# A change to a kernel

A Trainium2 kernel in raw Bass. Each change is traced through the code before it is run; then its result is given, and at the end why.

## The inputs

From the reference program:

~~~python
D_MODEL = 1024
BATCH = 1
SEQ = 256
DEPTH = 1
HEAD_DIM = 64
MOBA_HEADS = 8
MOBA_WIDTH = MOBA_HEADS * HEAD_DIM
MOBA_BLOCK = 256
MOBA_TOPK = 3
MOBA_Q_CHUNK = 16
DIFF_HEADS = 4
DIFF_QK_DIM = HEAD_DIM
DIFF_V_DIM = 2 * HEAD_DIM
DIFF_WIDTH = DIFF_HEADS * DIFF_V_DIM
MIX_WIDTH = MOBA_WIDTH + DIFF_WIDTH
IN_SPLITS = (MOBA_WIDTH, MOBA_WIDTH, MOBA_WIDTH,
             DIFF_HEADS * 2 * DIFF_QK_DIM, DIFF_HEADS * 2 * DIFF_QK_DIM, DIFF_WIDTH)
IN_COLS = sum(IN_SPLITS)
ATTN_Q_BLOCK = 128
ROPE_THETA = 10000.0
EPS = 1e-6
NEG_INF = -1e30
PEER_HEADS = 8
PEER_NKEYS = 128
PEER_EXPERTS = PEER_NKEYS * PEER_NKEYS
PEER_DK = 256
PEER_HALF = PEER_DK // 2
PEER_TOPK = 16
PEER_TOK_CHUNK = 128
MEM_LEN = 256
N_BRANCH = 3
MIX_W = D_MODEL // 2
CONV_K = 3
SB_HEADS = 8
SB_HEAD_DIM = MIX_W // SB_HEADS
SB_BLOCK = 128
RET_HEADS = 4
RET_HEAD_DIM = MIX_W // RET_HEADS
RET_CHUNK = 128
XA_HEADS = 4
XA_HEAD_DIM = D_MODEL // XA_HEADS
D_FF = 4 * D_MODEL
ROPE_BASE = 10000.0
def setup_inputs(seed=0):
    out = dict(first_inputs(seed))
    for name, value in second_inputs(seed + 1).items():
        if name != "x":
            out[name + "_2"] = value
    return out
def setup_inputs(seed=0):
    import zlib
    import numpy as np
    out = dict(_drawn_inputs(seed))
    spreads = {}
    factors = {'attn_norm': 3.49,
     'q_norm_moba': 6.968,
     'k_norm_moba': 8.0,
     'q_norm_diff': 8.0,
     'k_norm_diff': 8.0,
     'lambda_k1': 183.936,
     'lambda_q2': 7.039,
     'lambda_k2': 8.0,
     'moba_out_gain': 7.491,
     'diff_out_gain': 8.0,
     'ffn_norm': 8.0,
     'norm_mix_g_2': 3.257,
     'b_gate_2': 8.0,
     'conv_b_2': 7.764,
     'ret_norm_g_2': 8.0,
     'norm_xa_g_2': 8.0,
     'norm_mem_g_2': 8.0,
     'norm_mlp_g_2': 16.607,
     'final_g_2': 21.632,
     'lambda_q1': 64.0}
    for name, (base, spread) in spreads.items():
        noise = np.random.default_rng([zlib.crc32(name.encode()), seed]).standard_normal(out[name].shape)
        drawn = base * np.exp(spread * noise) if base else spread * noise
        out[name] = __import__('jax').numpy.asarray(drawn.astype(out[name].dtype))
    for name, factor in factors.items():
        out[name] = (out[name] * factor).astype(out[name].dtype)
    return out
~~~

## The kernel

This version passes the check below. Parts that the changes do not touch are left out, as marked.

~~~python
from contextlib import ExitStack
import numpy as np
import concourse.bass as bass
from concourse import mybir
F32 = mybir.dt.float32
F32R = mybir.dt.float32r
U32 = mybir.dt.uint32
ALU = mybir.AluOpType
ACT = mybir.ActivationFunctionType
AX = mybir.AxisListType.X
P = 128
D = 1024
KT = D // P
T = 256
TT = T // P
# ... lines 16 to 18 left out
RING = 4
CHUNK = 1024
SC = 384
PEER_H, PEER_K, NKEY = 8, 16, 128
EXPERTS = NKEY * NKEY
UNITS = TT * PEER_H
SLOTS = UNITS * PEER_K
BATCH = 4
GATHERS = 13
# ... lines 28 to 38 stand in the diff
for _h in range(2, PEER_H):
    QUERY_ORDER += [("query", _h), ("sub", _h - 1)]
QUERY_ORDER.append(("sub", PEER_H - 1))
STREAM = [("w_in", 24), ("xk", 8), ("xv0", 4), ("w_out", 8), ("query", 16), ("xv1", 4),
          ("in_nat", 20), ("in_sqk", 8), ("in_conv", 12), ("in_gate", 24), ("branch", 12), ("w_o", 8),
          ("xq", 8), ("xo", 8), ("mlp_up", 32), ("mlp_down", 32)]
FIRST = {}
# ... lines 46 to 69 left out
LAST = {_name: FIRST[_name] + _n - 1 for _name, _n in STREAM}
BEFORE = {"ffn": "w_out", "mix": "xv1", "xa": "w_o", "mlp": "xo", "final": "mlp_down"}
HALVES = {"mix": [(0, 0), (1, 0), (0, 1), (1, 1)]}
for _name in ("ffn", "xa", "mlp", "final"):
    HALVES[_name] = [(0, 0), (0, 1), (1, 0), (1, 1)]
NORMS = ["attn", "mem", "ffn", "mix", "xa", "mlp", "final"]
# ... lines 76 to 78 left out
def plan():
    order = []
    def add(key, chunk=None):
        order.append((key, chunk))
    def norm(name):
        for g in range(4):
            add((name, "hT", g))
    def natural(name, n_cols, kc, first):
        for n in range(n_cols):
            for t in range(TT):
                early = name in BEFORE.values() and n == n_cols - 1 and t == 0
                add((name, n, t), None if early else first + (n + 1) * kc - 1)
# ... lines 91 to 93 left out
    norm("attn")
    natural("w_in", 6, 4, FIRST["w_in"])
    norm("mem")
    for g in range(4):
        for half in range(2):
            add(("qkT", g, half))
    for step in range(12 + 4):
        for keys, _, _ in memory_work(step):
# ... lines 102 to 117 stand in the diff
    for kind, h in QUERY_ORDER:
        add((kind, h), FIRST["query"] + 2 * h + 1 if kind == "query" else None)
    for half in range(2):
        add(("y", 0, half))
    for key, chunk in values(1):
        add(key, chunk)
    for half in range(2):
        add(("y", 1, half))
    norm("mix")
# ... lines 127 to 165 left out
    norm("mlp")
# ... lines 167 to 175 left out
def sums_before(name, t):
    count = sum(len(HALVES.get(m, "tt")) for m in NORMS[:NORMS.index(name)])
    if name not in HALVES:
        return count + t + 1
# ... lines 180 to 186 stand in the diff
    return [([((name, n), FIRST[name] + 2 * n + 1)] if name == "xk" else values(n), name, n)
            for (name, n), at_step in MEMORY_STEPS.items() if at_step == step]
def split_order():
    keys = []
    for name in ("attn", "mem", "mixT", "ffn", "mix", "reT", "sbT", "xa", "xo_h", "mlp"):
# ... lines 192 to 198 stand in the diff
    with ExitStack() as ctx:
        sems = {}
        def S(name):
            if name not in sems:
                sems[name] = ctx.enter_context(nc.semaphore(name))
            return sems[name]
# ... lines 205 to 213 left out
        ring = tensor("ring", [RING, CHUNK])
# ... lines 215 to 219 left out
        xs = tensor("x_res", [TT, D])
# ... lines 221 to 235 left out
        def A(off, n):
            return arena[:, off:off + n]
# ... lines 238 to 249 left out
        rstd = {m: stats(TT) for m in NORMS}
# ... lines 251 to 253 left out
        hT_1 = [(first_hT[:, 0, k, :], first_hT[:, 1, k, :]) for k in range(KT)]
        hT_of = {m: hT_1 if m == "ffn" else hT for m in NORMS}
        xn = tiles(A(0, 2048))
# ... lines 257 to 263 left out
        pT = A(22784, 12 * SC).rearrange("p (m n) -> p m n", m=12)
        att = tiles(A(27392, 2048))
# ... lines 266 to 269 left out
        hd_ss = [stats(16) for _ in range(4)]
        hd_rs = [stats(16) for _ in range(4)]
        nmax, psums, prec = stats(32), stats(32), stats(32)
# ... lines 273 to 279 stand in the diff
        top_s = A(14336, 32).rearrange("p (w n) -> p w n", w=2)
        top_u = A(14368, 32).bitcast(U32).rearrange("p (w n) -> p w n", w=2)
        top_f = A(14400, 32).rearrange("p (w n) -> p w n", w=2)
# ... lines 283 to 290 left out
        best_s = A(15360, 256).rearrange("p (u n) -> p u n", u=UNITS)
# ... lines 292 to 294 left out
        neg_best, gsum, grec = stats(UNITS), stats(UNITS), stats(UNITS)
# ... lines 296 to 342 left out
        def wait_evacuated(eng, key):
            n = at[key][0]
            eng.wait_ge(bank_evacuated[n % 8], n // 8 + 1)
        def used_by(eng, slot):
# ... lines 347 to 349 left out
            elif slot < EARLY:
                eng.wait_ge(S("row_added"), slot + 1)
            else:
                eng.wait_ge(S("slot_used"), slot - EARLY - slot // n_tile + 1)
        class Own:
            def __init__(self, eng, name):
                self.eng, self.sem, self.n = eng, S(name), 0
            def mark(self, ins):
                ins.then_inc(self.sem, 1)
                self.n += 1
            def sync(self):
                if self.n:
                    self.eng.wait_ge(self.sem, self.n)
            def link(self, ins):
                self.mark(ins)
                self.sync()
# ... lines 366 to 371 left out
        ADDED = {"ffn": "w_out", "mix": "y", "xa": "w_o", "mlp": "xo", "final": "mlp_down"}
        seq = {m: i for i, m in enumerate(NORMS)}
# ... lines 374 to 377 left out
        def _(sp):
            for t in range(TT):
                sp.dma_start(xs[:, t, :], x_in[:, t, :]).then_inc(S(f"x_loaded{t}"), 16)
# ... lines 381 to 384 left out
            with sp.Fori(1, N_CHUNKS // RING) as it:
                for s in range(RING):
                    sp.wait_ge(S("lo_made"), it * RING + (s - RING + 1))
                    sp.dma_start(ring[:, s, :], stream[it * RING + s]).then_inc(slot_loaded[s], 16)
# ... lines 389 to 393 left out
        def _(pe):
# ... lines 395 to 438 left out
            def turn(key, parts):
                bank = open_bank(pe, key)
                for i, part in enumerate(parts):
                    mm = pe.transpose(bank[:, i * P:(i + 1) * P], part, ident)
                mm.then_inc(result_done, 1)
            def norm(name, src):
                four = [open_bank(pe, (name, "hT", g)) for g in range(4)]
                for t in range(TT):
                    if name in UNSCALED:
                        for key, tile, _ in nat_keys(ADDED[name]):
                            if tile == t:
                                wait_evacuated(pe, key)
                    else:
                        pe.wait_ge(S("xn_ready"), 2 * scaled_seq[name] + t + 1)
                    for g in range(4):
                        for i in range(2):
                            k = 2 * g + i
                            mm = pe.transpose(four[g][:, i * T + t * P:i * T + (t + 1) * P],
                                              src[:, t, k * P:(k + 1) * P], ident)
                        if t == TT - 1:
                            mm.then_inc(result_done, 1)
# ... lines 460 to 469 left out
            norm("mem", memn)
            for g in range(4):
                pe.wait_ge(S("roped"), g + 1)
                for half in range(2):
                    turn(("qkT", g, half), [proj1[g][:, t, p * P:(p + 1) * P]
                                            for p in (2 * half, 2 * half + 1) for t in range(TT)])
            def score(m):
# ... lines 477 to 482 left out
                          start=True, stop=True)
                pe.matmul(bank[:, P:SC], qkT[q][r:r + 64, pair, P:T], qkT[k][r:r + 64, pair, 0:T],
# ... lines 485 to 491 stand in the diff
                turn(("pT", u), [pm[:, m, i * P:(i + 1) * P] for i in range(3)])
            def attend(key, probs, v, w):
# ... lines 494 to 501 left out
            def memory(step):
                for _, name, n in memory_work(step):
                    if name == "xk":
                        transposed(name, n)
                    else:
                        natural(name, 4, n, h_, FIRST[f"xv{n}"] - 4 * n)
            for g in range(4):
                normed("mem")(g)
# ... lines 510 to 528 stand in the diff
            norm("ffn", xs)
            pe.wait_ge(S("subk_loaded"), 16)
            def sub_scores(h):
# ... lines 532 to 539 left out
            for kind, h in QUERY_ORDER:
                if kind == "query":
                    transposed("query", h, normed("ffn") if h == 0 else None, h_1)
                else:
                    sub_scores(h)
            for t in range(TT):
# ... lines 546 to 548 left out
                for i in range(first, n_tile):
# ... lines 550 to 552 left out
                    pe.wait_ge(S("diag_made"), slot - EARLY + 1)
# ... lines 554 to 626 left out
            for n in range(3):
                if n:
                    for g in range(2):
                        wait_evacuated(pe, (("sbT", "reT")[n - 1], g))
# ... lines 631 to 680 left out
        def _(act):
            own = Own(act, "act_own")
            made = [0]
            def hi_parts(last):
                while made[0] <= min(last, N_CHUNKS - 1):
                    c = made[0]
                    act.wait_ge(slot_loaded[c % RING], 16 * (c // RING + 1))
                    if c >= RING:
                        act.wait_ge(chunk_done, c - RING + 1)
# ... lines 690 to 695 left out
            def copy_out(key, dst, scale=1.0, n=512, last=True, src=None):
                hi_before(key)
                bank = take(act, key)
                ins = nc.scalar.activation(dst, bank[:, 0:n] if src is None else src(bank), ACT.Copy, scale=scale)
                if last:
                    ins.then_inc(evac_sem(key), 1)
            def split_hi(key, dsts, gains=None):
                hi_before(key)
                bank = take(act, key)
                for i, dst in enumerate(dsts):
                    ins = nc.scalar.activation(dst[0], bank[:, i * T:(i + 1) * T], ACT.Copy,
                                               scale=1.0 if gains is None else gains[i])
                ins.then_inc(S("split_hi"), 1)
            def sumsq(name, src, junk, of=range(TT)):
# ... lines 710 to 718 left out
                for i, (n, t) in enumerate(SUMS[name]):
# ... lines 720 to 725 left out
                    cols = slice(512 * n, 512 * n + 512)
                    nc.scalar.activation(junk[:, t, cols], src[:, t, cols], ACT.Square,
                                         accum_out=ss[name][:, n, t:t + 1]).then_inc(S("sumsq"), 1)
            def sub_out(h):
                hi_before(("sub", h))
                act.wait_ge(S("rstd"), 2 * seq["ffn"] + TT)
                bank = take(act, ("sub", h))
                for t in range(TT):
                    ins = nc.scalar.activation(scores[:, h, t, :, :], bank[:, 256 * t:256 * t + 256], ACT.Copy,
                                               scale=rstd["ffn"][:, t:t + 1])
                ins.then_inc(evac_sem(("sub", h)), 1)
            def norm_out(name, gcol):
                for g in range(4):
                    ks = (2 * g, 2 * g + 1)
# ... lines 740 to 744 left out
            for n in range(6):
                for t in range(TT):
                    hi_before(("w_in", n, t))
                    bank = take(act, ("w_in", n, t))
                    if n < 4:
                        nc.scalar.activation(sq1[n][:, t * 512:(t + 1) * 512], bank[:, :], ACT.Square)\
# ... lines 751 to 758 left out
                    sumsq("mem", mem, memn)
            norm_out("mem", con("g_mem"))
            for g in range(4):
# ... lines 762 to 768 stand in the diff
                                     accum_out=psums[:, 2 * m + 1:2 * m + 2]).then_inc(S("exps"), 1)
            def park(keys, name, n):
                for i, (key, _) in enumerate(keys):
                    piece = n if name == "xk" else 4 + 2 * i + n
                    place = stage[n if name == "xk" else 4 + 2 * n + i]
                    copy_out(key, place)
                    wait_evacuated(act, key)
                    act.dma_start(kv_park[:, piece, :], place).then_inc(S("kv_parked"), 16)
# ... lines 777 to 801 stand in the diff
            sumsq("ffn", xs, xn, (0,))
            norm_out("ffn", con("g_ffn"))
            sumsq("ffn", xs, xn, (1,))
            def gate_exps(u):
                act.wait_ge(S("gate_args"), u + 1)
                nc.scalar.activation(gates[:, 16 * u:16 * u + 16], best_s[:, u, :], ACT.Exp,
                                     bias=neg_best[:, u:u + 1], accum_out=gsum[:, u:u + 1])\
                  .then_inc(S("gate_exps"), 1)
            def weights(slot, count):
                act.wait_ge(S("dots"), slot + count)
# ... lines 812 to 819 stand in the diff
                for ins in weights(slot, count):
                    own.mark(ins)
                own.sync()
                for i in range(slot, slot + count):
                    if i >= EARLY + DIAGS:
# ... lines 825 to 827 left out
            for kind, h in QUERY_ORDER:
                if kind == "query":
                    if h >= 2:
                        wait_evacuated(act, ("sub", h - 2))
# ... lines 832 to 849 stand in the diff
                        hi_parts(LAST["xv1"] + RING)
                    if slot < SLOTS - BATCH:
                        weigh(slot)
                    else:
                        for i, count in LAST_BATCHES:
                            weigh(i, count)
                    if b == 3 and u + 2 < UNITS:
                        gate_exps(u + 2)
                    if u == PEER_H and b == 3:
                        sumsq("mix", xs, xn, (0,))
            sumsq("mix", xs, xn, (1,))
# ... lines 861 to 880 left out
            def sigmoid_gate(c):
                hi_before(("in_gate", c))
                bank = take(act, ("in_gate", c))
                for i in range(2):
                    j = 2 * c + i
                    ins = nc.scalar.activation(gate[:, j // KT, j % KT, :], bank[:, i * T:(i + 1) * T], ACT.Sigmoid,
                                               bias=con("b_gate")[:, j:j + 1])
                ins.then_inc(evac_sem(("in_gate", c)), 1)
# ... lines 889 to 903 left out
            for g in range(2):
                ks = (2 * g, 2 * g + 1)
# ... lines 906 to 916 left out
            for h in range(4):
# ... lines 918 to 920 left out
                for t in range(TT):
                    i = 2 * h + t
                    ins = nc.scalar.activation(xp[:, h, t, :], bank[:, t * T:(t + 1) * T], ACT.Exp,
                                               bias=xmax[:, i:i + 1], scale=score_scale[:, t:t + 1], accum_out=xsum[:, i:i + 1])
                ins.then_inc(evac_sem(("xs", h)), 1)
# ... lines 926 to 945 left out
        def _(pool):
            own = Own(pool, "pool_own")
            def rsqrt(dst, src, inv_n, done):
                own.link(nc.gpsimd.tensor_scalar(dst, src, inv_n, EPS, ALU.mult, ALU.add))
                w = dst.shape[1]
                nc.gpsimd.tensor_tensor(dst, dst, minus_half[:, 0:w], ALU.pow).then_inc(done, 1)
            def norm_tile(name, t):
                pool.wait_ge(S("sumsq"), sums_before(name, t))
                dst, first = rstd[name][:, t:t + 1], ss[name][:, 0, t:t + 1]
                if name in HALVES:
                    own.link(nc.gpsimd.tensor_scalar(first, first, 1.0 / D, EPS, ALU.mult, ALU.add))
                    own.link(nc.gpsimd.tensor_scalar(dst, ss[name][:, 1, t:t + 1], 1.0 / D, first, ALU.mult, ALU.add))
                else:
                    own.link(nc.gpsimd.tensor_scalar(dst, first, 1.0 / D, EPS, ALU.mult, ALU.add))
                nc.gpsimd.tensor_tensor(dst, dst, minus_half[:, 0:1], ALU.pow).then_inc(S("rstd"), 1)
            def norm(name):
                if name in BEFORE:
                    lo_parts(LAST[BEFORE[name]] + (RING if name in UNSCALED else 0))
                norm_tile(name, 0)
                if name in BEFORE:
                    lo_parts(LAST[BEFORE[name]] + RING - 2)
                norm_tile(name, 1)
# ... lines 968 to 972 left out
            def lo_parts(last):
                last = min(last, N_CHUNKS - 1)
                while made[0] <= last:
                    loops = (last + 1 - made[0]) // RING
                    if made[0] % RING == 0 and loops > 1 and made[0] > max(DVE_CHUNKS):
                        with pool.Fori(made[0] // RING, made[0] // RING + loops) as it:
                            for s in range(RING):
                                lo_part(s, it * RING + s)
                        made[0] += RING * loops
                    elif made[0] in DVE_CHUNKS:
                        pool.wait_ge(S("lo_by_dve"), DVE_CHUNKS.index(made[0]) + 1)
                        i = DVE_CHUNKS.index(made[0])
                        nc.gpsimd.memset(lo_mark[:, i:i + 1], 0.0).then_inc(S("lo_made"), 1)
                        made[0] += 1
                    else:
                        lo_part(made[0] % RING, made[0])
                        made[0] += 1
            own.link(nc.gpsimd.memset(minus_half, -0.5))
            norm("attn")
            for g in range(4):
                lo_parts(FIRST["w_in"] + 4 * (g + 1) - 1 + RING + 1)
                pool.wait_ge(S("head_sums"), g + 1)
                rsqrt(hd_rs[g], hd_ss[g], 1.0 / 64, S("head_rstd"))
# ... lines 996 to 1005 stand in the diff
                pool.wait_ge(S("experts_ready"), u + 1)
                if EARLIER[slot] is not None:
                    used_by(pool, EARLIER[slot])
                elif b >= 11:
                    pool.wait_ge(chunk_done, LAST["xv1"] + 1)
# ... lines 1011 to 1016 left out
            for slot in range(SLOTS):
                if slot in LO_AT:
                    lo_parts(FIRST["query"] + LO_AT[slot])
                if slot == VALUES_AT + 3 * PEER_K:
                    lo_parts(LAST["xv1"] + RING)
# ... lines 1022 to 1031 left out
        def _(dve):
            own = Own(dve, "dve_own")
            v = nc.vector
            def split_lo(key, dsts, gains=None):
                bank = take(dve, key)
                dve.wait_ge(S("split_hi"), split_at[key])
                for i, dst in enumerate(dsts):
                    b = bank[:, i * T:(i + 1) * T]
                    if gains is None:
                        ins = v.tensor_tensor(dst[1], b, dst[0].bitcast(F32), ALU.subtract)
                    else:
                        ins = v.scalar_tensor_tensor(dst[1], b, gains[i], dst[0].bitcast(F32), ALU.mult, ALU.subtract)
                ins.then_inc(evac_sem(key), 1)
            def scaled(name, t, src, dst):
                dve.wait_ge(S("rstd"), 2 * seq[name] + t + 1)
                v.tensor_scalar(dst[:, t, :], src[:, t, :], rstd[name][:, t:t + 1], None, ALU.mult)\
                 .then_inc(S("xn_ready"), 1)
            def norm_low(name, gcol):
                for g in range(4):
                    ks = (2 * g, 2 * g + 1)
                    split_lo((name, "hT", g), [hT_of[name][k] for k in ks], [gcol[:, k:k + 1] for k in ks])
            def norm(name, src, dst, gcol):
                for t in range(TT):
                    scaled(name, t, src, dst)
                norm_low(name, gcol)
            def add(key, t, cols):
                bank = take(dve, key)
                if key[0] == "mlp_down":
                    v.scalar_tensor_tensor(xs[:, t, cols], bank[:, :], hidden_scale[:, t:t + 1], xs[:, t, cols],
                                           ALU.mult, ALU.add).then_inc(evac_sem(key), 1)
                    return
                v.tensor_tensor(xs[:, t, cols], xs[:, t, cols], bank[:, :], ALU.add).then_inc(evac_sem(key), 1)
            def add_and_scale(name, finish):
                keys = {(cols.start // 512, t): (key, t, cols) for key, t, cols in nat_keys(ADDED[name])}
                for i, part in enumerate(HALVES[name]):
                    add(*keys[part])
                    if finish and all(p in HALVES[name][:i + 1] for p in ((0, part[1]), (1, part[1]))):
                        for n in range(2):
                            wait_evacuated(dve, keys[n, part[1]][0])
# ... lines 1071 to 1100 left out
            v.tensor_scalar(ghead[:, 4:8], con("g_heads")[:, 4:8], 1.0 - LAMBDA_INIT, None, ALU.mult)\
             .then_inc(S("head_gain"), 1)
            low_part(DVE_CHUNKS[1])
            for g in range(4):
# ... lines 1105 to 1110 left out
                for t in range(TT):
# ... lines 1112 to 1118 left out
                    own.mark(v.tensor_tensor(o1, qt, cg.unsqueeze(1).to_broadcast([P, nh, w, 64]), ALU.mult))
                    own.mark(v.tensor_tensor(o2[:, :, :, 0:32], qt[:, :, :, 32:64],
                                             sg[:, :, 0:32].unsqueeze(1).to_broadcast([P, nh, w, 32]), ALU.mult))
                    v.tensor_tensor(o2[:, :, :, 32:64], qt[:, :, :, 0:32],
                                    sg[:, :, 32:64].unsqueeze(1).to_broadcast([P, nh, w, 32]), ALU.mult)\
# ... lines 1124 to 1127 left out
                own.link(v.tensor_tensor(qn, t1, t2, ALU.add))
                dve.wait_ge(S("head_rstd"), g + 1)
                v.tensor_tensor(pg.rearrange("p (h n) -> p h n", n=64), qn.rearrange("p (h n) -> p h n", n=64),
                                hd_rs[g].unsqueeze(2).to_broadcast([P, 16, 64]), ALU.mult).then_inc(S("roped"), 1)
            dve.wait_ge(S("lam_exp"), 1)
            own.link(v.tensor_tensor(lam[:, 4:5], lam[:, 3:4], lam[:, 2:3], ALU.subtract))
            own.link(v.tensor_scalar(lam[:, 5:6], lam[:, 4:5], -LAMBDA_INIT, None, ALU.add))
# ... lines 1135 to 1143 stand in the diff
                        wait_evacuated(dve, ("score", m))
                        v.tensor_reduce(nmax[:, 2 * m:2 * m + 1], pm[:, m, 0:P], AX, ALU.max, negate=True)
# ... lines 1146 to 1155 stand in the diff
                                                 lam[:, 5:6], None, ALU.mult))
                        for t, cols in ((0, slice(0, P)), (1, slice(P, SC))):
                            own.mark(v.tensor_scalar(pm[:, a, cols], pm[:, a, cols],
                                                     prec[:, 2 * a + t:2 * a + t + 1], None, ALU.mult))
                        own.sync()
                        for t, cols in ((0, slice(0, P)), (1, slice(P, SC))):
                            ins = v.scalar_tensor_tensor(pm[:, a, cols], pm[:, a + 1, cols],
# ... lines 1163 to 1170 stand in the diff
                                              prec[:, 2 * u:2 * u + 2].unsqueeze(2).to_broadcast([P, 2, 64]),
                                              ALU.mult)
                    else:
# ... lines 1174 to 1204 stand in the diff
                own.sync()
                own.link(v.match_replace(vals, best[:, 0:8], vals, -3.0e38))
                own.link(v.max(best[:, 8:16], vals))
                own.mark(v.max_index(idx[:, 8:16], best[:, 8:16], vals))
            def select(u, part):
                t, h = u // PEER_H, u % PEER_H
                own.sync()
                if part < 2:
                    if part == 0:
                        wait_evacuated(dve, ("sub", h))
                    top16(scores[:, h, t, part, :], top_s[:, part, :], top_u[:, part, :])
                elif part == 2:
                    own.mark(v.tensor_copy(top_f, top_u))
                    own.link(v.tensor_tensor(cand.rearrange("p (a b) -> p a b", a=16),
                                             top_s[:, 0, :].unsqueeze(2).to_broadcast([P, 16, 16]),
                                             top_s[:, 1, :].unsqueeze(1).to_broadcast([P, 16, 16]), ALU.add))
                    top16(cand, best_s[:, u, :], pos_u)
                    own.sync()
                    v.tensor_scalar(neg_best[:, u:u + 1], best_s[:, u, 0:1], -1.0, None, ALU.mult)\
                     .then_inc(S("gate_args"), 1)
                else:
                    own.mark(v.tensor_scalar(half_u[:, 0, :], pos_u, 4, None, ALU.logical_shift_right))
                    own.mark(v.tensor_scalar(half_u[:, 1, :], pos_u, 15, None, ALU.bitwise_and))
                    own.sync()
                    own.link(v.tensor_copy(half_f, half_u))
                    for w in range(2):
                        own.mark(v.tensor_tensor(same[:, 256 * w:256 * w + 256].rearrange("p (k a) -> p k a", k=16),
                                                 half_f[:, w, :].unsqueeze(2).to_broadcast([P, 16, 16]),
                                                 con("iota")[:, 0:16].unsqueeze(1).to_broadcast([P, 16, 16]),
                                                 ALU.is_equal))
                    own.sync()
                    for w in range(2):
                        eq = same[:, 256 * w:256 * w + 256].rearrange("p (k a) -> p k a", k=16)
                        own.mark(v.tensor_tensor(eq, eq, top_f[:, w, :].unsqueeze(1).to_broadcast([P, 16, 16]),
                                                 ALU.mult))
                    own.sync()
                    own.link(v.tensor_reduce(slot_i.rearrange("p w n -> p (w n)"),
                                             same.rearrange("p (k a) -> p k a", a=16), AX, ALU.add))
                    v.scalar_tensor_tensor(expert_u[:, 16 * u:16 * u + 16], slot_i[:, 0, :], float(NKEY),
                                           slot_i[:, 1, :], ALU.mult, ALU.add).then_inc(S("experts_ready"), 1)
            def finish_gates(u):
                dve.wait_ge(S("gate_exps"), u + 1)
                own.link(v.reciprocal(grec[:, u:u + 1], gsum[:, u:u + 1]))
                g = gates[:, 16 * u:16 * u + 16]
                v.tensor_scalar(g, g, grec[:, u:u + 1], None, ALU.mult).then_inc(S("gates_ready"), 1)
            def dot(slot):
                b = BUFFER[slot]
                dve.wait_ge(S(f"rows_landed{b}"), 16 * USES[slot])
                v.tensor_tensor_reduce(out=rows_buf[b][:, 0:D], in0=xn[:, slot // (PEER_H * PEER_K), :], in1=rows_buf[b][:, 0:D],
                                       scale=1.0, scalar=0.0, op0=ALU.mult, op1=ALU.add,
                                       accum_out=dots[:, slot:slot + 1]).then_inc(S("dots"), 1)
            mix = {(cols.start // 512, t): (key, t, cols) for key, t, cols in nat_keys("y")}
# ... lines 1257 to 1259 left out
            def mix_scale(t):
                for n in range(2):
                    wait_evacuated(dve, mix[n, t][0])
                scaled("mix", t, xs, xn)
            def add_row(slot):
                dve.wait_ge(S("early_weights"), slot + 1)
                if slot:
# ... lines 1267 to 1291 stand in the diff
            dve.wait_ge(S("c3_loaded"), 16 * len(c3_parts))
            cos = o_c3["cos"].rearrange("p (t n) -> p t n", t=TT)
            sin = o_c3["sin"].rearrange("p (t n) -> p t n", t=TT)
            for w, (src, dst) in enumerate(((rq, rqr), (rk, rkr))):
# ... lines 1296 to 1300 left out
                own.mark(v.tensor_tensor(d_, s_, cos.unsqueeze(2).to_broadcast([P, 2, 4, 128]), ALU.mult))
                for a, b in ((0, 64), (64, 0)):
                    own.mark(v.tensor_tensor(u_[:, :, :, a:a + 64], s_[:, :, :, b:b + 64],
                                             sin[:, :, a:a + 64].unsqueeze(2).to_broadcast([P, 2, 4, 64]), ALU.mult))
# ... lines 1305 to 1362 left out
            v.tensor_reduce(r_ss, rsq.rearrange("p (h n) -> p h n", n=128), AX, ALU.add).then_inc(S("ret_sums"), 1)
# ... lines 1364 to 1368 left out
            for g in range(2):
                ks = (2 * g, 2 * g + 1)
# ... lines 1371 to 1375 left out
            for n in range(3):
                for c in range(2):
                    for half in range(2):
# ... lines 1379 to 1387 left out
                        else:
                            wait_evacuated(dve, ("in_gate", (n * KT + k) // 2))
                            wait_evacuated(dve, ("branch", n - 1, c, half))
# ... lines 1391 to 1401 left out
            dve.wait_ge(S("rstd"), 2 * seq["xa"] + TT)
# ... lines 1403 to 1408 left out
            for h in range(4):
                wait_evacuated(dve, ("xs", h))
# ... lines 1411 to 1424 left out
            dve.wait_ge(S("rstd"), 2 * seq["mlp"] + TT)
            own.link(v.tensor_tensor(hidden_scale, rstd["mlp"], rstd["mlp"], ALU.mult))
            def to_output(t):
                dve.wait_ge(S("rstd"), 2 * seq["final"] + t + 1)
# ... lines 1429 to 1436 left out
def transposed_chunks(w):
    k, n = w.shape
    cols = CHUNK * P // k
# ... lines 1440 to 1475 left out
    cut = [w_in[:, h * i:h * i + h] for i in (0, 1, 3, 4, 2, 5)]
# ... lines 1477 to 1500 left out
        np.eye(P, dtype=f), rows(np.arange(P, dtype=f)), columns(a["attn_norm"]), columns(a["ffn_norm"]),
# ... lines 1502 to 1525 left out
~~~

## The check

Each version is built for the chip and then run in the instruction-level simulator with its race detector on. The run must end, and the outputs must be finite and agree with the reference within bounds. A version can fail by a data race, a semaphore race, a deadlock, NaN or inf, wrong values, a read of memory that it has not written, or a refusal by the build. The simulator fills memory that was never written with NaN and refuses most reads of bytes that still belong to an earlier tile.

## Change 1, to the kernel above

~~~diff
--- before.py
+++ after.py
@@ -28,11 +28,11 @@
 VALUES_AT = 32
 DIAGS = 8
 LAST_BATCHES = [(SLOTS - 4, 2), (SLOTS - 2, 1), (SLOTS - 1, 1)]
-FIRST_LO = 10
-LO_AT = {2: 10, 4: 11, 6: 12, 8: 13, 9: 14, 10: 15, 16: 16, 18: 17, 20: 18, 22: 19}
-EARLY = 16
+FIRST_LO = 8
+EARLY = 8
+LO_AT = {2: 8, 4: 9, 6: 10, 8: 13, 10: 14, 12: 15, 16: 15 + RING}
 PARTS_AT = [5, 8, 11, 14]
-BUFFER = [s % 8 if s < EARLY else (s - 8) % 11 if s < 60 else (s - 49) % GATHERS for s in range(SLOTS)]
+BUFFER = [s % 8 if s < 2 * EARLY else (s - 8) % 11 if s < 60 else (s - 49) % GATHERS for s in range(SLOTS)]
 USES = [BUFFER[:s + 1].count(BUFFER[s]) for s in range(SLOTS)]
 EARLIER = [max((i for i in range(s) if BUFFER[i] == BUFFER[s]), default=None) for s in range(SLOTS)]
 QUERY_ORDER = [("query", 0), ("sub", 0), ("query", 1)]
@@ -102,16 +102,18 @@
             for key, chunk in keys:
                 add(key, chunk)
         if step < 12:
-            for m in maps_of(step):
+            for m in maps_of(HEAD_ORDER[step]):
                 add(("score", m))
         if 3 <= step < 15:
-            add(("pT", step - 3))
+            add(("pT", HEAD_ORDER[step - 3]))
         if step >= 4:
-            add(("pv", step - 4))
+            add(("pv", HEAD_ORDER[step - 4]))
+    for g in MIX_ORDER[:2]:
+        add(("mixT", g))
     for keys, _, _ in memory_work(16):
         for key, chunk in keys:
             add(key, chunk)
-    for g in range(4):
+    for g in MIX_ORDER[2:]:
         add(("mixT", g))
     natural("w_out", 2, 4, FIRST["w_out"])
     norm("ffn")
@@ -180,7 +182,10 @@
     return count + 1 + max(i for i, (_, tile) in enumerate(SUMS[name]) if tile == t)
 def maps_of(unit):
     return [unit] if unit < 8 else [8 + 2 * (unit - 8), 9 + 2 * (unit - 8)]
-MEMORY_STEPS = {("xk", 0): 2, ("xk", 1): 5, ("xk", 2): 8, ("xk", 3): 12, ("xv", 0): 16}
+HEAD_ORDER = [8, 0, 9, 1, 10, 2, 11, 3, 4, 5, 6, 7]
+MAP_ORDER = [m for unit in HEAD_ORDER for m in maps_of(unit)]
+MIX_ORDER = [2, 3, 0, 1]
+MEMORY_STEPS = {("xk", 0): 2, ("xk", 1): 5, ("xk", 2): 8, ("xk", 3): 11, ("xv", 0): 16}
 def values(n):
     return [(("xv", n, t), LAST[f"xv{n}"]) for t in range(TT)]
 def memory_work(step):
@@ -192,7 +197,7 @@
         if name in NORMS:
             keys += [(name, "hT", g) for g in range(4)]
         else:
-            keys += [(name, g) for g in range(2 if name in ("reT", "sbT") else 4)]
+            keys += [(name, g) for g in (MIX_ORDER if name == "mixT" else range(2 if name in ("reT", "sbT") else 4))]
     return {key: i + 1 for i, key in enumerate(keys)}
 def build(nc, x_in, mem_in, stream, sub_keys, experts, ffn_rows, c1_in, c2_in, c3_in, fg_in, out):
     at = plan()
@@ -273,7 +278,7 @@
         lam = stats(8)
         o_ss, o_rs = stats(24), stats(24)
         ghead = stats(8)
-        gain_rows = A(31488, 1024)
+        gain_rows = A(7168, 1024)
         queryT = A(6144, 1024).rearrange("p (h w t) -> p h w t", h=2, w=2)
         subk = A(8192, 2048).rearrange("p (j n) -> p j n", j=16)
         scores = A(10240, 4096).rearrange("p (h t w n) -> p h t w n", h=8, t=TT, w=2)
@@ -485,7 +490,7 @@
                           start=True, stop=True).then_inc(result_done, 1)
             def turn_probs(u):
                 if u < 8:
-                    pe.wait_ge(S("exps"), u + 1)
+                    pe.wait_ge(S("exps"), MAP_ORDER.index(u) + 1)
                 else:
                     pe.wait_ge(S("diffed"), u - 7)
                 m = maps_of(u)[0]
@@ -510,19 +515,21 @@
             for step in range(16):
                 memory(step)
                 if step < 12:
-                    for m in maps_of(step):
+                    for m in maps_of(HEAD_ORDER[step]):
                         score(m)
                 if 3 <= step < 15:
-                    turn_probs(step - 3)
+                    turn_probs(HEAD_ORDER[step - 3])
                 if step >= 4:
-                    u = step - 4
+                    u = HEAD_ORDER[step - 4]
                     g, w, h = (4, 64, u) if u < 8 else (5, 128, u - 8)
                     wait_evacuated(pe, ("pT", u))
                     attend(("pv", u), pT[:, u, :], [proj1[g][:, t, h * w:(h + 1) * w] for t in range(TT)], w)
-            memory(16)
-            pe.wait_ge(S("att_normed"), 1)
-            for g in range(4):
-                turn(("mixT", g), [att[:, t, k * P:(k + 1) * P] for k in (2 * g, 2 * g + 1) for t in range(TT)])
+            for half in range(2):
+                pe.wait_ge(S("att_normed"), half + 1)
+                for g in MIX_ORDER[2 * half:2 * half + 2]:
+                    turn(("mixT", g), [att[:, t, k * P:(k + 1) * P] for k in (2 * g, 2 * g + 1) for t in range(TT)])
+                if half == 0:
+                    memory(16)
             for n in range(2):
                 natural("w_out", 4, n, h_1, FIRST["w_out"],
                         (lambda g: wait_evacuated(pe, ("mixT", g))) if n == 0 else None)
@@ -762,7 +769,7 @@
                 for half in range(2):
                     copy_out(("qkT", g, half), qkT[g][:, 2 * half:2 * half + 2, :])
             def exps(m):
-                act.wait_ge(S("maxes"), m + 1)
+                act.wait_ge(S("maxes"), MAP_ORDER.index(m) + 1)
                 nc.scalar.activation(pm[:, m, 0:P], pm[:, m, 0:P], ACT.Exp, bias=nmax[:, 2 * m:2 * m + 1],
                                      accum_out=psums[:, 2 * m:2 * m + 1])
                 nc.scalar.activation(pm[:, m, P:SC], pm[:, m, P:SC], ACT.Exp, bias=nmax[:, 2 * m + 1:2 * m + 2],
@@ -777,25 +784,33 @@
             def memory_out(step):
                 for keys, name, n in memory_work(step):
                     park(keys, name, n)
+            def att_square(units, cols):
+                for u in units:
+                    wait_evacuated(act, ("pv", u))
+                nc.scalar.activation(xn[:, :, cols], att[:, :, cols], ACT.Square).then_inc(S("att_squares"), 1)
+            def mix_hi(g):
+                ks = (2 * g, 2 * g + 1)
+                split_hi(("mixT", g), [hT_1[k] for k in ks], [ghead[:, k:k + 1] for k in ks])
             act.wait_ge(S("roped"), 4)
             for step in range(13):
                 if step < 12:
-                    for m in maps_of(step):
+                    for m in maps_of(HEAD_ORDER[step]):
                         exps(m)
                 memory_out(step + 2)
                 if step >= 1:
-                    u = step - 1
+                    u = HEAD_ORDER[step - 1]
                     copy_out(("pT", u), pT[:, u, :], n=SC)
+                if step == 11:
+                    att_square(range(8, 12), slice(512, 1024))
             memory_out(15)
             hi_parts(LAST["xv0"])
-            for u in range(4, 12):
-                wait_evacuated(act, ("pv", u))
-            nc.scalar.activation(xn, att, ACT.Square).then_inc(S("att_squares"), 1)
+            act.wait_ge(S("head_gain"), 1)
+            att_square(range(8), slice(0, 512))
+            for g in MIX_ORDER[:2]:
+                mix_hi(g)
             memory_out(16)
-            act.wait_ge(S("head_gain"), 1)
-            for g in range(4):
-                ks = (2 * g, 2 * g + 1)
-                split_hi(("mixT", g), [hT_1[k] for k in ks], [ghead[:, k:k + 1] for k in ks])
+            for g in MIX_ORDER[2:]:
+                mix_hi(g)
             act.wait_ge(S("kv_parked"), 16 * 6)
             act.dma_start(subk, sub_keys).then_inc(S("subk_loaded"), 16)
             act.dma_start(gain_rows, ffn_rows).then_inc(S("gain_loaded"), 16)
@@ -812,8 +827,8 @@
                 g = gelus[:, slot % 16:slot % 16 + count]
                 own.link(nc.scalar.activation(g, dots[:, slot:slot + count], ACT.Gelu))
                 act.wait_ge(S("gates_ready"), slot // PEER_K + 1)
-                if EARLY <= slot < EARLY + 16:
-                    act.wait_ge(S("row_added"), slot - EARLY + count)
+                if 16 <= slot < 16 + EARLY:
+                    act.wait_ge(S("row_added"), slot - 16 + count)
                 return [nc.scalar.activation(w_slot[:, i % 16:i % 16 + 1], gelus[:, i % 16:i % 16 + 1],
                                              ACT.Copy, scale=gates[:, i:i + 1]) for i in range(slot, slot + count)]
             def weigh(slot, count=BATCH):
@@ -832,18 +847,15 @@
                     copy_out(("query", h), queryT[:, h % 2, :, :])
                 else:
                     sub_out(h)
-                    if h == 2:
+                    if h == 4:
                         gate_exps(0)
-                    if 3 <= h < 7:
-                        slot = BATCH * (h - 3)
-                        for ins in weights(slot, BATCH):
+                        gate_exps(1)
+                    if 5 <= h < 7:
+                        for ins in weights(BATCH * (h - 5), BATCH):
                             ins.then_inc(S("early_weights"), 1)
-                    if h == 4:
-                        gate_exps(1)
             hi_parts(LAST["query"] + RING)
-            gate_exps(2)
-            for u in range(1, UNITS):
-                for b in range(PEER_K // BATCH):
+            for u in range(UNITS):
+                for b in range(EARLY // BATCH if u == 0 else 0, PEER_K // BATCH):
                     slot = u * PEER_K + b * BATCH
                     if slot == VALUES_AT + 4 * BATCH:
                         park(values(1), "xv", 1)
@@ -996,10 +1008,14 @@
             lo_parts(LAST["w_in"])
             norm("mem")
             lo_parts(LAST["xv0"])
+            pool.wait_ge(S("att_sums"), 1)
+            rsqrt(o_rs[:, 16:24], o_ss[:, 16:24], 1.0 / 128, S("att_rstd"))
             pool.wait_ge(S("att_sums"), 2)
             rsqrt(o_rs[:, 0:16], o_ss[:, 0:16], 1.0 / 64, S("att_rstd"))
-            rsqrt(o_rs[:, 16:24], o_ss[:, 16:24], 1.0 / 128, S("att_rstd"))
-            norm("ffn")
+            lo_parts(LAST["w_out"] + 1)
+            norm_tile("ffn", 0)
+            lo_parts(LAST["w_out"] + 3)
+            norm_tile("ffn", 1)
             lo_parts(FIRST["query"] + FIRST_LO - 1)
             def gather(slot):
                 u, b = slot // PEER_K, BUFFER[slot]
@@ -1135,9 +1151,16 @@
             dve.wait_ge(S("mem_loaded"), 16)
             norm("mem", mem, memn, con("g_mem"))
             mask = o_c2["mask"]
-            for step in range(12 + 2):
+            a0 = att[:, :, 0:512].rearrange("p t (h n) -> p t h n", n=64)
+            a1 = att[:, :, 512:1024].rearrange("p t (h n) -> p t h n", n=128)
+            r0 = o_rs[:, 0:16].rearrange("p (t h) -> p t h", t=TT)
+            r1 = o_rs[:, 16:24].rearrange("p (t h) -> p t h", t=TT)
+            def mix_lo(g):
+                ks = (2 * g, 2 * g + 1)
+                split_lo(("mixT", g), [hT_1[k] for k in ks], [ghead[:, k:k + 1] for k in ks])
+            for step in range(12 + 3):
                 if step < 12:
-                    for m in maps_of(step):
+                    for m in maps_of(HEAD_ORDER[step]):
                         bank = take(dve, ("score", m))
                         v.scalar_tensor_tensor(pm[:, m, :], bank[:, 0:SC], 0.125, mask, ALU.mult, ALU.add)\
                          .then_inc(evac_sem(("score", m)), 1)
@@ -1146,10 +1169,10 @@
                         v.tensor_reduce(nmax[:, 2 * m + 1:2 * m + 2], pm[:, m, P:SC], AX, ALU.max, negate=True)\
                          .then_inc(S("maxes"), 1)
                 if 1 <= step < 13:
-                    u = step - 1
+                    u = HEAD_ORDER[step - 1]
                     a = maps_of(u)[0]
                     n = 2 * len(maps_of(u))
-                    dve.wait_ge(S("exps"), maps_of(u)[-1] + 1)
+                    dve.wait_ge(S("exps"), MAP_ORDER.index(maps_of(u)[-1]) + 1)
                     own.link(v.reciprocal(prec[:, 2 * a:2 * a + n], psums[:, 2 * a:2 * a + n]))
                     if u >= 8:
                         own.link(v.tensor_scalar(prec[:, 2 * a + 2:2 * a + 4], prec[:, 2 * a + 2:2 * a + 4],
@@ -1163,8 +1186,17 @@
                                                          prec[:, 2 * a + 2 + t:2 * a + 3 + t], pm[:, a, cols],
                                                          ALU.mult, ALU.add)
                         ins.then_inc(S("diffed"), 1)
-                if step >= 2:
-                    u = step - 2
+                if step == 13:
+                    dve.wait_ge(S("att_squares"), 1)
+                    v.tensor_reduce(o_ss[:, 16:24].rearrange("p (t h) -> p t h", t=TT),
+                                    xn[:, :, 512:1024].rearrange("p t (h n) -> p t h n", n=128), AX, ALU.add)\
+                     .then_inc(S("att_sums"), 1)
+                if step == 14:
+                    dve.wait_ge(S("att_rstd"), 1)
+                    v.tensor_tensor(a1, a1, r1.unsqueeze(3).to_broadcast([P, 2, 4, 128]), ALU.mult)\
+                     .then_inc(S("att_normed"), 1)
+                if step >= 3:
+                    u = HEAD_ORDER[step - 3]
                     bank = take(dve, ("pv", u))
                     if u < 8:
                         ins = v.tensor_tensor(att[:, :, u * 64:(u + 1) * 64], tiles(bank[:, 0:128]),
@@ -1174,31 +1206,19 @@
                         h = u - 8
                         ins = v.tensor_copy(att[:, :, 512 + h * P:512 + (h + 1) * P], tiles(bank[:, 0:256]))
                     ins.then_inc(evac_sem(("pv", u)), 1)
-            dve.wait_ge(S("att_squares"), 1)
+            dve.wait_ge(S("att_squares"), 2)
             v.tensor_reduce(o_ss[:, 0:16].rearrange("p (t h) -> p t h", t=TT),
                             xn[:, :, 0:512].rearrange("p t (h n) -> p t h n", n=64), AX, ALU.add)\
              .then_inc(S("att_sums"), 1)
-            v.tensor_reduce(o_ss[:, 16:24].rearrange("p (t h) -> p t h", t=TT),
-                            xn[:, :, 512:1024].rearrange("p t (h n) -> p t h n", n=128), AX, ALU.add)\
-             .then_inc(S("att_sums"), 1)
+            for g in MIX_ORDER[:2]:
+                mix_lo(g)
             dve.wait_ge(S("att_rstd"), 2)
-            a0 = att[:, :, 0:512].rearrange("p t (h n) -> p t h n", n=64)
-            a1 = att[:, :, 512:1024].rearrange("p t (h n) -> p t h n", n=128)
-            r0 = o_rs[:, 0:16].rearrange("p (t h) -> p t h", t=TT)
-            r1 = o_rs[:, 16:24].rearrange("p (t h) -> p t h", t=TT)
-            own.link(v.tensor_tensor(a0, a0, r0.unsqueeze(3).to_broadcast([P, 2, 8, 64]), ALU.mult))
-            v.tensor_tensor(a1, a1, r1.unsqueeze(3).to_broadcast([P, 2, 4, 128]), ALU.mult)\
+            v.tensor_tensor(a0, a0, r0.unsqueeze(3).to_broadcast([P, 2, 8, 64]), ALU.mult)\
              .then_inc(S("att_normed"), 1)
-            for g in range(4):
-                ks = (2 * g, 2 * g + 1)
-                split_lo(("mixT", g), [hT_1[k] for k in ks], [ghead[:, k:k + 1] for k in ks])
+            for g in MIX_ORDER[2:]:
+                mix_lo(g)
             add_and_scale("ffn", None)
             norm_low("ffn", con("g_ffn"))
-            dve.wait_ge(S("gain_loaded"), 16)
-            for t in range(TT):
-                dve.wait_ge(S("rstd"), 2 * seq["ffn"] + t + 1)
-                own.mark(v.scalar_tensor_tensor(xn[:, t, :], xs[:, t, :], rstd["ffn"][:, t:t + 1], gain_rows,
-                                                ALU.mult, ALU.mult))
             def top16(vals, best, idx):
                 own.link(v.max(best[:, 0:8], vals))
                 own.mark(v.max_index(idx[:, 0:8], best[:, 0:8], vals))
@@ -1267,25 +1287,32 @@
                     dve.wait_ge(S("row_added"), slot)
                 v.scalar_tensor_tensor(xs[:, 0, :], rows_buf[BUFFER[slot]][:, D:2 * D], w_slot[:, slot:slot + 1],
                                        xs[:, 0, :], ALU.mult, ALU.add).then_inc(S("row_added"), 1)
-            for part in range(4):
-                select(0, part)
-            for part in range(4):
-                select(1, part)
-            finish_gates(0)
+            for u in range(2):
+                for part in range(4):
+                    select(u, part)
+            dve.wait_ge(S("gain_loaded"), 16)
+            for t in range(TT):
+                dve.wait_ge(S("rstd"), 2 * seq["ffn"] + t + 1)
+                own.mark(v.scalar_tensor_tensor(xn[:, t, :], xs[:, t, :], rstd["ffn"][:, t:t + 1], gain_rows,
+                                                ALU.mult, ALU.mult))
+            own.sync()
             for u in range(UNITS):
                 for k in range(PEER_K):
+                    slot = u * PEER_K + k
                     if k in PARTS_AT and u + 2 < UNITS:
                         select(u + 2, PARTS_AT.index(k))
                     if k == 8 and u == PEER_H:
                         mix_add(0)
                     if k == 10 and u == PEER_H + 1:
                         mix_scale(0)
+                    if slot == BATCH:
+                        finish_gates(0)
                     if k == (13 if u == 0 else 3) and u + 1 < UNITS:
                         finish_gates(u + 1)
-                    slot = u * PEER_K + k
+                    if slot in (EARLY, EARLY + BATCH):
+                        for early in range(slot - EARLY, slot - EARLY + BATCH):
+                            add_row(early)
                     dot(slot)
-                    if BATCH <= slot < EARLY + BATCH:
-                        add_row(slot - BATCH)
             mix_add(1)
             mix_scale(1)
             norm_low("mix", con("g_mix"))
~~~

### Trace

1. The hunks in order.
- Constants: `EARLY` 16→8, `FIRST_LO` 10→8, new `LO_AT`, `BUFFER` bound now `2 * EARLY`.
- `plan()`: heads follow `HEAD_ORDER`; `mixT` 2,3 come before `xv` 0, and 0,1 after.
- `MEMORY_STEPS`: `xk` 3 moves to step 11. `split_order` uses `MIX_ORDER`.
- `gain_rows` moves from 31488 to 7168.
- PE: `exps` thresholds, head loop, split `att_normed`.
- ACT: `maxes` thresholds, `att_square` in two halves, `mix_hi`, the `w_slot` guard, early weights at h=5,6, and the unit loop from 0.
- Pool: `att_rstd` in two stages, and `norm("ffn")` opened up.
- DVE: pv evacuation at `step - 3`, early reduce and scale of the diff half, xn after the selects, rows added at slots 8 and 12.

2. Thresholds. `MAP_ORDER` = [8,9,0,10,11,1,12,13,2,14,15,3,4,5,6,7]. DVE increments `maxes` once per map in this order; ACT waits `index + 1` and increments `exps` likewise. Head 8: DVE waits `exps` 2 (map 9). Head 0: 3. Head 7: 16. `diffed` rises for 8,9,10,11 in that order, so `u-7` holds. Closed.

3. Does the PE key order match the plan? Step 4: score(10), `pT` 0, `pv` 8 on both sides. Step 11: `xk` 3, score(7), `pT` 4, `pv` 3. After step 15: `mixT` 2,3, `xv` 0 (t=0,1), `mixT` 0,1. They match. `split_at` numbers `mixT` 2,3,0,1, as ACT and DVE run them.

4. Can the head loop lock through banks? Keys at the tail: step 11 `xk`3, sc7, pT4, pv3; step 12 pT5, pv4; step 13 pT6, pv5; step 14 pT7, pv6; step 15 pv7. pT7 needs `xk` 3's bank, freed at ACT step 9. pv6 needs sc7, freed at DVE step 11. pv7 needs pT4, freed at ACT step 9. `mixT` 2 needs pv3, which DVE frees at step 10. In the middle, DVE step s takes the pv of PE step s+1, while PE step s+1 reuses at most banks that DVE frees by step s. Closed.

5. DVE step 13 waits `att_squares` 1. ACT issues it at step 11 after pv 8..11 are evacuated; pv 11 is `HEAD_ORDER[6]`, taken at DVE step 9. DVE step 14 waits `att_rstd` 1, which Pool gives after `lo_parts(LAST["xv0"])`. Those need hi parts; ACT calls `hi_parts(LAST["xv0"])` after step 12, whose pT7 needs no DVE step 14. Chunk room needs `xk` 3's matmuls, from PE step 11. ACT then waits for pv 7, taken in DVE step 14. No cycle.

6. Same-engine hazards of `a1` at step 14: its inputs were written by DVE's pv copies. The Trainium skill's Vector engine page says the DRAIN does not make a same-engine read-after-write safe. Here ACT waited for those evacuations before `att_squares`, and DVE waited on that, so completion was observed. ACT's read of att ends before the in-place write by the same wait. `a0` has the same chain through `att_squares` 2. PE reads cols 512.. only after `att_normed` 1, and a0 touches cols 0..511.

7. xn is now partly written at ACT step 11 while pv matmuls still run. Does A(0,2048) alias something live? By then `exps(7)` has waited all 16 `maxes`, so every score read of qkT is finished. The v operands in `proj1[4]` are still read; their addresses are left out. Likewise `first_hT` is now written by `mix_hi(2)` before `xv` 0 runs, and its place and that of `stage` are left out. No printed line shows an overlap.

8. Heads 8.. first: PE step 0 reads the diff q/k of `qkT`; the wait inside `score` is left out. `proj1[5]` is read at step 4; more than eight keys follow `("w_in",5,t)`, so each bank reuse has observed its evacuation. `lam[:, 5:6]` is computed with `own.link` before the loop.

9. `mix_hi(2)` uses `ghead[:, 4:8]`. ACT waits `head_gain` first; DVE's own later read follows `split_hi`, so its write is observed too.

10. `gain_rows` at 7168..8191: `queryT` is 6144..7167 and `subk` starts at 8192, so it fits the gap exactly. The DMA follows `kv_parked` 96 (4 xk + 2 xv = 6 parks) and all pv work. The late read of gains no longer meets gathers at 31488. xn is written after select(0), select(1); `rstd` is waited; `own.sync()` precedes the first dot. xs tile 0 is changed only later, first by `add_row(0)`.

11. Pool's ffn norm: lo up to LAST+1, tile 0, LAST+3, tile 1. Could ACT need more lo parts before `sub_out(0)`, which waits for both rstd? A hi part c waits `chunk_done` c-3 chunks. Before sub 0 PE has run query 0 (chunks LAST+1,+2), so hi reaches at most LAST+6, whose load needs lo LAST+2. That is made before tile 1, and its own hi was already demanded earlier by the old, stricter call.

12. Gather against early rows, the tightest chain. Slots 0..7 use buffers 0..7; slot 8 reuses buffer 0 and waits `row_added` 1. DVE adds rows 0..3 at slot 8 before dot(8), waiting `early_weights`. ACT gives those at h=5, needing `dots` 4 and `gates_ready` 1; `finish_gates(0)` runs at slot 4, its `gate_exps(0)` at h=4. Sub 5 stands after query 6, which needs chunks 12,13. `LO_AT[8]` = 13 runs before gather 8. Closed.

13. Slot 10 makes lo 14. Slot 12 makes lo 15 before gather 12 waits `row_added` 5. That needs `early_weights` 5, given at h=6, after query 7 (chunks 14,15), with `dots` 8 already reached. Closed. Slot 16 makes 16..19: chunk 19 needs chunk 15 done and its hi from `hi_parts(LAST["query"] + RING)`, which ACT reaches after h=7. Closed.

14. Later trips. ACT starts at slot 8: `dots` 12. After slot 12, `gate_exps(2)`; DVE's `finish_gates(2)` at slot 19 wants 3, and ACT needs only `dots` 16. `select(2, 2)` at slot 11 gives its argument. Slot 19 (buffer 0) has `EARLIER` 8: `slot_used` 8-8-0+1 = 1, PE's first diag matmul. Weights at 16..19 overwrite `w_slot` 0..3 after `row_added` 4; 20..23 after 8. Slots 8..15 of `w_slot` are no longer read by DVE. The last unit keeps its batches.

15. PE's `first` and the diag index are left out; the printed `slot - EARLY + 1` and `used_by` follow `EARLY`, so they agree with a start at 8.

16. Weighing: no cycle, miscount or unordered pair is found in the printed lines. The riskiest access is gather 8 into buffer 0, closed by `row_added` 1 with lo 13 made beforehand. The remaining doubt is the early xn write and the early `first_hT` write against unseen arena neighbours. The forecast is a pass.

Verdict before the run: it passes the check (chance of passing: 77 in 100).

### Result

The version passed the check. It also gave the right result on a Trainium2 chip.

## Why change 1 passed

A near version failed with a data race:

~~~text
RaceCondition: Single-core race (core 0)
WRITE(arena_58) without proper synchronization with prior op WRITE(arena_58) that updates gain_loaded to 16, but this WRITE only waited on gain_loaded >= 0. Both are SDMA packets (numbered per (queue, engine) ring, over the whole run, in the order their producers registered them): prior is packets on HWDGE queue of Activation (qActDynamicHW) engines 0,1,2,3,4,5,6,7,8,9,10,11,12,13,14,15 (#8 on engine 0); current is packets on SWDGE queue 0 (qPoolDynamic) engines 0,1,2,3,4,5,6,7,8,9,10,11,12,13,14,15 (#7 on engine 0): different DMA queues, and nothing but a waited semaphore orders packets acros [cut]
[cut]
~~~

From that version to this one:

~~~diff
--- before.py
+++ after.py
@@ -279,5 +279,5 @@
         o_ss, o_rs = stats(24), stats(24)
         ghead = stats(8)
-        gain_rows = A(31488, 1024)
+        gain_rows = A(7168, 1024)
         queryT = A(6144, 1024).rearrange("p (h w t) -> p h w t", h=2, w=2)
         subk = A(8192, 2048).rearrange("p (j n) -> p j n", j=16)
~~~

The change moves the DVE's `dve.wait_ge(S("gain_loaded"), 16)` behind `select(0, ...)` and `select(1, ...)`. Before, it stood ahead of them, so `experts_ready` 1 and 2 also told Pool that the gain DMA had landed. Now a gather of slots 0..7 passes `pool.wait_ge(S("experts_ready"), u + 1)` with no such fact, and the printed Pool lines never wait on `gain_loaded`.

`gain_rows = A(7168, 1024)` keeps this safe. `queryT` covers 6144 to 7167 and `subk` starts at 8192, so the rows fill 7168 to 8191 exactly and stay clear of both. DVE still waits 16 before it reads them.

The near version differs only in keeping `A(31488, 1024)`. Its message names two writes to `arena_58`: packets on the Activation HWDGE queue that update `gain_loaded` to 16, and packets on Pool's SWDGE queue that waited only for `gain_loaded >= 0`. These are the load from `ffn_rows` and, likely, a gather into a row buffer over the old place; the buffers' addresses are not printed.

The rule stands in the message, nothing but a waited semaphore orders packets across queues, and the Trainium skill's DMA page agrees: the ordering to rely on is the completion semaphore. The old kernel had the same address and was protected by the earlier DVE wait.

The trace in hindsight. The forecast was right. Step 10 decided it: "fits the gap exactly" recounts as 6144 + 1024 = 7168 and 7168 + 1024 = 8192, and it saw that the gains leave the gathers' region. It spoke of the late read; the near run shows two DMA writes colliding, from the same cause, the `gain_loaded` wait placed after `experts_ready`. Step 16 ranked gather 8 above this access.

No conclusion is false here, but step 3 writes `score(10)` for head 10, whose keys at step 4 are `("score", 12)` and `("score", 13)`. Steps 7, 8 and 15 rested partly on left-out lines: the arena neighbours of `xn` and `first_hT`, the wait inside `score`, and PE's `first`. The pass settles these for the simulator, and the chip's result was right too.

To carry over. When a wait for a DMA is moved past the semaphore increment that releases another queue's DMA, list what that increment used to imply, and check whether the two destinations share bytes.
